# A change to a kernel

A Trainium2 kernel in Tile. Each change is traced through the code before it is run; then its result is given, and at the end why.

## The inputs

From the reference program:

~~~python
D_MODEL = 1024
BATCH = 1
SEQ = 2048
DEPTH = 1
N_META = 16
D_MIX = D_MODEL
CONV_WIDTH = D_MIX // 4
HG_WIDTH = D_MIX // 2
HG_HEAD_DIM = 128
HG_HEADS = HG_WIDTH // HG_HEAD_DIM
POOL_WIDTH = D_MIX - CONV_WIDTH - HG_WIDTH
POOL_WINDOWS = (2, 4, 8, 16)
POOL_GROUPS = len(POOL_WINDOWS)
POOL_GROUP_DIM = POOL_WIDTH // POOL_GROUPS
SHORT_CONV_K = 3
FFN_CONV_K = 3
D_FF = 2816
CHUNK = 64
D_IN = 3 * CONV_WIDTH + 4 * HG_WIDTH + POOL_WIDTH
ALPHA = (2 * DEPTH) ** 0.25
BETA = (8 * DEPTH) ** -0.25
LN_EPS = 1e-5
RMS_EPS = 1e-6
F_FLOOR = 1e-30
SPLIT_SIZES = (CONV_WIDTH,) * 3 + (HG_WIDTH,) * 4 + (POOL_WIDTH,)
SPLIT_IDX = tuple(int(s) for s in np.cumsum(SPLIT_SIZES)[:-1])
kernel_name = "hymba_conv_hgrn2_pool_deepnorm"
_first_inputs = setup_inputs
_narrow_inputs = setup_inputs
~~~

The reference program's inputs, by name, type and shape:

~~~text
x: float32 [1, 2048, 1024]
meta_tokens: float32 [16, 1024]
hg_lower_bounds: float32 [1, 512]
w_in: float32 [1, 1024, 3072]
w_conv: float32 [1, 256, 3]
w_pool: float32 [1, 4, 64, 64]
pool_scale: float32 [1, 256]
hg_norm_g: float32 [1, 128]
w_o: float32 [1, 1024, 1024]
ln1_g: float32 [1, 1024]
ln1_b: float32 [1, 1024]
w_up: float32 [1, 1024, 5632]
w_ffn_conv: float32 [1, 5632, 3]
b_ffn_conv: float32 [1, 5632]
w_down: float32 [1, 2816, 1024]
ln2_g: float32 [1, 1024]
ln2_b: float32 [1, 1024]
~~~

## The kernel

This version passes the check below.

~~~python
import math
from collections import deque
from contextlib import ExitStack
import concourse.bass as bass
import concourse.tile as tile
from concourse import mybir
from concourse.masks import make_identity
F32 = mybir.dt.float32
F32R = mybir.dt.float32r
U32 = mybir.dt.uint32
AF = mybir.ActivationFunctionType
ALU = mybir.AluOpType
PSUM = bass.MemoryType.PSUM
DRAM = bass.MemoryType.DRAM
P = 128
D = 1024
KT = D // P
SEQ = 2048
NM = 16
TOT = SEQ + NM
NB = 4
TB = SEQ // NB
TT = TB // P
WC = NM + TB
FF = 2816
FT = FF // P
NH = 4
HG = NH * P
T_CB, T_CC, T_CV, T_Q, T_F, T_PV = 0, 2, 4, 6, 10, 14
POOL_WINDOWS = (2, 4, 8, 16)
LEVELS = (2, 4, 8, 16, 32, 64)
ALPHA = 2.0 ** 0.25
LN_EPS = 1e-5
RMS_EPS = 1e-6
F_FLOOR = 1e-30
WORK = 9
AHEAD = 1000
BEHIND = 300
PACE = 1.1
def bcast_rows(row, n):
    return bass.AP(row.tensor, row.offset, [[0, n], row.ap[-1]])
class Common:
    def __init__(self, ctx, tc):
        self.tc, self.nc = tc, tc.nc
        nc = self.nc
        self.const = ctx.enter_context(tc.tile_pool(name="const", bufs=1))
        self.act = ctx.enter_context(tc.tile_pool(name="act", bufs=1))
        self.wpool = ctx.enter_context(tc.tile_pool(name="w", bufs=3))
        self.rows = ctx.enter_context(tc.tile_pool(name="rows", bufs=5))
        self.small = ctx.enter_context(tc.tile_pool(name="small", bufs=2))
        self.ps = ctx.enter_context(tc.tile_pool(name="ps", bufs=8, space=PSUM))
        self.ident = self.const.tile([P, P], F32, name="ident")
        make_identity(nc, self.ident)
        self.eps = self.const.tile([P, 2], F32, name="eps")
        nc.vector.memset(self.eps[:, 0:1], LN_EPS)
        nc.vector.memset(self.eps[:, 1:2], RMS_EPS)
        self.xT_hi = [self.act.tile([P, WC], F32R, name=f"xhi{k}") for k in range(KT)]
        self.xT_lo = [self.act.tile([P, WC], F32R, name=f"xlo{k}") for k in range(KT)]
        self.cat_hi = [self.act.tile([P, WC], F32R, name=f"chi{k}") for k in range(KT)]
        self.cat_lo = [self.act.tile([P, WC], F32R, name=f"clo{k}") for k in range(KT)]
    def bank(self):
        return self.ps.tile([P, 512], F32, tag="bank", name="bank")
    def row_tile(self):
        return self.rows.tile([P, D], F32, tag="row", name="row")
    def split(self, hi, lo, src):
        self.nc.scalar.copy(hi, src)
        self.nc.vector.tensor_sub(lo, src, hi.bitcast(F32))
    def mm3(self, out, a_hi, a_lo, b_hi, b_lo, first, last):
        mm = self.nc.tensor.matmul
        mm(out, lhsT=a_hi, rhs=b_hi, start=first, stop=False)
        mm(out, lhsT=a_hi, rhs=b_lo, start=False, stop=False)
        mm(out, lhsT=a_lo, rhs=b_hi, start=False, stop=last)
    def load_unit(self, src):
        with self.tc.high_priority(offset=AHEAD):
            raw = self.wpool.tile([P, 1024], F32, tag="w_raw", name="w_raw")
            self.nc.sync.dma_start(raw, src)
        for g in range(2):
            with self.tc.high_priority(offset=AHEAD):
                hi = self.wpool.tile([P, 512], F32R, tag="w_hi", name="w_hi")
                lo = self.wpool.tile([P, 512], F32R, tag="w_lo", name="w_lo")
                self.split(hi, lo, raw[:, g * 512:(g + 1) * 512])
            yield g, hi, lo
    def cols_proj(self, unit, pieces):
        banks = [self.bank() for _ in pieces]
        for g, hi, lo in self.load_unit(unit):
            for (c, n), u in zip(pieces, banks):
                for k in range(4 * g, 4 * g + 4):
                    kc = slice((k % 4) * P, (k % 4 + 1) * P)
                    self.mm3(u[:, 0:n], hi[:, kc], lo[:, kc], self.xT_hi[k][:, c:c + n],
                             self.xT_lo[k][:, c:c + n], k == 0, k == KT - 1)
            yield
        return [(u, c, n) for (c, n), u in zip(pieces, banks)]
    def rows_proj(self, a_hi, a_lo, units, tiles, fill=None):
        banks = [self.bank() for _ in tiles]
        kt = len(a_hi)
        if fill:
            next(fill)
        for kk in range(kt // 2):
            for g, hi, lo in self.load_unit(units[kk]):
                k = 2 * kk + g
                if fill:
                    next(fill, None)
                for (c, n), u in zip(tiles, banks):
                    self.mm3(u[0:n], a_hi[k][:, c:c + n], a_lo[k][:, c:c + n], hi, lo, k == 0, k == kt - 1)
                yield
        return [(u, c, n) for (c, n), u in zip(tiles, banks)]
    def take_columns(self, src, first):
        for k in range(KT):
            if k % 2 == 0:
                raw = self.row_tile().rearrange("p (k c) -> p k c", k=2)
                self.nc.scalar.dma_start(raw, src[:, k:k + 2, :])
            if k == 0 and first is not None:
                early = self.small.tile([P, KT * NM], F32, tag="early", name="early", bufs=1)
                self.nc.scalar.dma_start(early, first)
            self.split(self.xT_hi[k][:, NM:], self.xT_lo[k][:, NM:], raw[:, k % 2, :])
            if first is not None:
                self.split(self.xT_hi[k][:, 0:NM], self.xT_lo[k][:, 0:NM], early[:, k * NM:(k + 1) * NM])
            yield
    def transpose_rows(self, src, t0, n, c0):
        nc = self.nc
        r = min(n, P)
        for k in range(KT):
            if k % 2 == 0:
                xs = self.row_tile().rearrange("p (t c) -> p t c", t=TT)
                nc.scalar.dma_start(
                    xs[0:r, 0:n // r, :], src[t0:t0 + n, k * P:(k + 2) * P].rearrange("(t p) c -> p t c", p=r))
            pt = self.bank()
            for t in range(n // r):
                nc.tensor.transpose(
                    pt[:, t * r:(t + 1) * r], xs[0:r, t, (k % 2) * P:(k % 2 + 1) * P], self.ident[0:r, 0:r])
            self.split(self.xT_hi[k][:, c0:c0 + n], self.xT_lo[k][:, c0:c0 + n], pt[:, 0:n])
            yield
    def load_norm(self, g, b):
        self.g_sb = self.const.tile([P, D], F32, tag="ln_g", name="ln_g")
        self.nc.gpsimd.dma_start(self.g_sb, bcast_rows(g, P))
        self.b_sb = self.const.tile([P, D], F32, tag="ln_b", name="ln_b")
        self.nc.gpsimd.dma_start(self.b_sb, bcast_rows(b, P))
    def layer_norm(self, tiles, n):
        with self.tc.high_priority(offset=-BEHIND):
            self.norm_rows(tiles, n)
    def norm_rows(self, tiles, n):
        nc = self.nc
        mv = self.small.tile([P, TT, 2], F32, tag="ln_mv", name="ln_mv")
        for t, r in enumerate(tiles):
            st = self.small.tile([P, 2, 6], F32, tag="ln_st", name="ln_st")
            for h in range(2):
                nc.vector.bn_stats(st[:n, h, :], r[:n, h * 512:(h + 1) * 512])
            nc.vector.bn_aggr(mv[:n, t, :], st[:n])
        rs = self.small.tile([P, TT], F32, tag="ln_rs", name="ln_rs")
        nc.scalar.activation(rs[:n, :len(tiles)], mv[:n, :len(tiles), 1], AF.Sqrt, bias=self.eps[:n, 0:1])
        nc.vector.reciprocal(rs[:n, :len(tiles)], rs[:n, :len(tiles)])
        for t, r in enumerate(tiles):
            nc.vector.scalar_tensor_tensor(r[:n], in0=r[:n], scalar=mv[:n, t, 0:1], in1=self.g_sb[:n],
                                           op0=ALU.subtract, op1=ALU.mult)
            nc.vector.scalar_tensor_tensor(r[:n], in0=r[:n], scalar=rs[:n, t:t + 1], in1=self.b_sb[:n],
                                           op0=ALU.mult, op1=ALU.add)
class Mixers:
    def __init__(self, ctx, cm, lower, w_feat, w_rows, w_conv, w_pool, pool_scale, norm_g, w_o, x, xT, meta,
                 metaT, ln1, x1):
        self.cm, self.nc = cm, cm.nc
        nc, tc = cm.nc, cm.tc
        self.x, self.xT, self.meta, self.metaT, self.ln1, self.x1 = x, xT, meta, metaT, ln1, x1
        self.key_eng = nc.gpsimd
        self.pooled = []
        self.w_feat, self.w_rows, self.w_o = w_feat, w_rows, w_o
        cpool = ctx.enter_context(tc.tile_pool(name="m_const", bufs=1))
        self.ipool = ctx.enter_context(tc.tile_pool(name="m_i", bufs=5))
        self.hpool = ctx.enter_context(tc.tile_pool(name="m_h", bufs=1))
        self.ng = cpool.tile([P, P], F32, name="ng")
        nc.gpsimd.dma_start(self.ng, bcast_rows(norm_g, P))
        self.ctaps = cpool.tile([P, 2, 3], F32, name="ctaps")
        nc.gpsimd.dma_start(self.ctaps, w_conv.rearrange("(j p) k -> p j k", p=P))
        self.pscale = cpool.tile([P, 2], F32, name="pscale")
        nc.gpsimd.dma_start(self.pscale, pool_scale.rearrange("o (j p) -> p (o j)", p=P))
        self.wp = cpool.tile([P, 2, P], F32, name="wp")
        nc.vector.memset(self.wp, 0.0)
        for m in range(2):
            for h in range(2):
                nc.gpsimd.dma_start(self.wp[h * 64:(h + 1) * 64, m, h * 64:(h + 1) * 64], w_pool[2 * m + h])
        self.lower_bounds(cpool, lower)
        self.level_masks(cpool)
        self.cnt = cpool.tile([P, 2, NM], F32, name="cnt")
        for m in range(2):
            nc.gpsimd.iota(self.cnt[:, m, :], pattern=[[1, NM]], base=1, channel_multiplier=0,
                           allow_small_or_imprecise_dtypes=True)
            for h in range(2):
                hs = slice(h * 64, (h + 1) * 64)
                nc.vector.tensor_scalar_min(self.cnt[hs, m, :], self.cnt[hs, m, :],
                                            float(POOL_WINDOWS[2 * m + h]))
        nc.vector.reciprocal(self.cnt, self.cnt)
        self.a_buf = [cpool.tile([P, TT, P], F32, name=f"a{i}") for i in range(2)]
        self.a_meta = cpool.tile([NM, NM], F32, name="a_meta")
        for t in self.a_buf + [self.a_meta]:
            nc.vector.memset(t, 0.0)
        self.inv = cpool.tile([P, WC], F32, name="inv")
        nc.vector.memset(self.inv, 1.0)
        self.state = [cpool.tile([P, P], F32, name=f"state{h}") for h in range(NH)]
        self.chalo = [cpool.tile([P, 2], F32, name=f"chalo{m}") for m in range(2)]
        self.phalo = [cpool.tile([P, NM], F32, name=f"phalo{m}") for m in range(2)]
    def lower_bounds(self, pool, lower):
        nc = self.nc
        depth = lower.shape[0]
        z = pool.tile([P, NH, depth], F32, name="lb_z")
        for l in range(depth):
            nc.gpsimd.dma_start(z[:, :, l], lower[l:l + 1, :].rearrange("o (h p) -> p (o h)", p=P))
        m = pool.tile([P, NH], F32, name="lb_m")
        nc.vector.tensor_reduce(m, z, axis=mybir.AxisListType.X, op=ALU.max)
        for l in range(depth):
            nc.vector.tensor_sub(z[:, :, l], z[:, :, l], m)
        nc.scalar.activation(z, z, AF.Exp)
        nc.vector.tensor_reduce(m, z, axis=mybir.AxisListType.X, op=ALU.add)
        nc.vector.reciprocal(m, m)
        p0 = pool.tile([P, NH], F32, name="lb_p0")
        nc.vector.tensor_mul(p0, z[:, :, 0], m)
        self.lb = pool.tile([P, NH], F32, name="lb")
        nc.vector.tensor_sub(self.lb, p0, p0)
        self.oml = pool.tile([P, NH], F32, name="oml")
        nc.vector.tensor_scalar(self.oml, self.lb, -1.0, 1.0, op0=ALU.mult, op1=ALU.add)
        self.noml = pool.tile([P, NH], F32, name="noml")
        nc.vector.tensor_scalar(self.noml, self.oml, -1.0, None, op0=ALU.mult)
    def level_masks(self, pool):
        nc = self.nc
        self.masks = {}
        for h in (1, 2, 4, 8, 16):
            mk = pool.tile([P, P], F32, name=f"mask{h}")
            nc.gpsimd.memset(mk, 1.0)
            a = P // (2 * h)
            if h > 1:
                v = mk.rearrange("p (a u s) -> p a u s", u=2, s=h)
                nc.gpsimd.memset(v[:, :, 0, :], 0.0)
                t, pat = v[:, :, 1, :], [[1, a], [0, h]]
                tests = [(ALU.is_ge, 0, -2 * h, 1), (ALU.is_gt, h, 2 * h, -1)]
                for op, base, step, sign in tests:
                    nc.gpsimd.affine_select(out=t, in_=t, compare_op=op, fill=0.0, base=base,
                                            pattern=[[step, a], [0, h]], channel_multiplier=sign)
            else:
                v = mk.rearrange("p (a u) -> p a u", u=2)
                tests = [(0, ALU.is_equal, 0, -2, 1), (1, ALU.is_ge, 0, -2, 1), (1, ALU.is_ge, 1, 2, -1)]
                for u, op, base, step, sign in tests:
                    nc.gpsimd.affine_select(out=v[:, :, u], in_=v[:, :, u], compare_op=op, fill=0.0, base=base,
                                            pattern=[[step, a]], channel_multiplier=sign)
            self.masks[h] = mk.bitcast(U32)
    def row_tiles(self, b):
        return ([(0, NM)] if b == 0 else []) + [(NM + t * P, P) for t in range(TT)]
    def col_pieces(self, b):
        return [(0, WC // 2), (WC // 2, WC // 2)] if b == 0 else [(NM, TB)]
    def span(self, b):
        return slice(0 if b == 0 else NM, WC)
    def cols(self, b, i):
        return self.cm.cols_proj(self.w_feat[i], self.col_pieces(b))
    def values(self, b, fill):
        vals = []
        for u, c, n in (yield from self.cm.rows_proj(self.cm.xT_hi, self.cm.xT_lo, self.w_rows[0],
                                                     self.row_tiles(b), fill)):
            t = self.ipool.tile([P, HG], F32, tag="val", name="val")
            self.nc.scalar.copy(t[0:n], u[0:n])
            vals.append(t)
        return vals
    def gates(self, b, gates):
        for u, c, n in (yield from self.cm.rows_proj(self.cm.xT_hi, self.cm.xT_lo, self.w_rows[1],
                                                     self.row_tiles(b))):
            t = self.ipool.tile([P, HG], F32, tag="gate", name="gate")
            self.nc.scalar.activation(t[0:n], u[0:n], AF.Sigmoid)
            self.nc.vector.tensor_mul(t[0:n], t[0:n], u[0:n])
            tv = t.rearrange("p (h e) -> p h e", h=NH)
            self.nc.gpsimd.tensor_mul(tv[0:n], tv[0:n], self.ng[0:n].unsqueeze(1).to_broadcast([n, NH, P]))
            gates.append(t)
    def wide(self, tag, bufs):
        return self.hpool.tile([P, WC], F32, tag=tag, name=tag, bufs=bufs)
    def head_inputs(self, b, h):
        nc, s = self.nc, self.span(b)
        sig = self.wide("work", WORK)
        for u, c, n in (yield from self.cols(b, T_F + h)):
            nc.scalar.activation(sig[:, c:c + n], u[:, 0:n], AF.Sigmoid)
        pre = self.wide("pre", 2)
        nc.vector.tensor_scalar(pre[:, s], sig[:, s], self.oml[:, h:h + 1], self.lb[:, h:h + 1],
                                op0=ALU.mult, op1=ALU.add)
        nc.vector.tensor_scalar_max(pre[:, s], pre[:, s], F_FLOOR)
        k = self.wide("k", 2)
        nc.vector.tensor_scalar(k[:, s], sig[:, s], 1.0, self.noml[:, h:h + 1], op0=ALU.subtract, op1=ALU.mult)
        q = self.wide("q", 2)
        for u, c, n in (yield from self.cols(b, T_Q + h)):
            nc.scalar.mul(q[:, c:c + n], u[:, 0:n], P ** -0.5)
        return q, k, pre
    def head(self, b, h, q, k, pre, vals, gates, sums, outs):
        nc, cm, s, bank = self.nc, self.cm, self.span(b), self.cm.bank
        mm = nc.tensor.matmul
        def runs(t, w, sl):
            return t[:, sl].rearrange("p (a u s) -> p a u s", u=2, s=w)
        post = self.wide("work", WORK)
        prep, postp, invp = (runs(t, 1, s) for t in (pre, post, self.inv))
        nc.gpsimd.memset(postp[:, :, 1, :], 1.0)
        nc.scalar.copy(postp[:, :, 0, :], prep[:, :, 1, :])
        nc.vector.reciprocal(invp[:, :, 0, :], prep[:, :, 1, :])
        kB, qB = self.wide("work", WORK), self.wide("work", WORK)
        self.key_eng.tensor_mul(kB[:, s], k[:, s], post[:, s])
        nc.vector.tensor_mul(qB[:, s], q[:, s], self.inv[:, s])
        nc.vector.tensor_mul(prep[:, :, 1, :], prep[:, :, 1, :], prep[:, :, 0, :])
        yield 2
        A, Am = self.a_buf[h % 2], self.a_meta
        main = [NM + t * P for t in range(TT)]
        def level(w, ka, qa):
            pt = bank()
            for t, c in enumerate(main):
                mm(pt[:, t * P:(t + 1) * P], lhsT=ka[:, c:c + P], rhs=qa[:, c:c + P], start=True, stop=True)
            nc.vector.copy_predicated(A, self.masks[w].unsqueeze(1).to_broadcast([P, TT, P]),
                                      pt.rearrange("p (t c) -> p t c", t=TT))
            if b == 0 and w < NM:
                pm = bank()
                mm(pm[0:NM, 0:NM], lhsT=ka[:, 0:NM], rhs=qa[:, 0:NM], start=True, stop=True)
                nc.vector.copy_predicated(Am, self.masks[w][0:NM, 0:NM], pm[0:NM, 0:NM])
        def level_wide(w, M):
            pt = bank()
            starts = range(0, P, 2 * w)
            for t, c in enumerate(main):
                for o in starts:
                    mm(pt[o:o + w, t * P + o + w:t * P + o + 2 * w],
                       lhsT=M[:, c + o:c + o + w], rhs=M[:, c + o + w:c + o + 2 * w], start=True, stop=True)
            ptv = pt.rearrange("p (t c) -> p t c", t=TT)
            for o in starts:
                nc.vector.tensor_copy(A[o:o + w, :, o + w:o + 2 * w], ptv[o:o + w, :, o + w:o + 2 * w])
        level(1, kB, qB)
        for w in LEVELS:
            sl = slice(0 if b == 0 and w < NM else NM, WC)
            M = self.wide("work", WORK)
            Mv, kv, qv, prev, postv = (runs(t, w, sl) for t in (M, k, q, pre, post))
            end = [P, prev.shape[1], w]
            self.key_eng.tensor_mul(Mv[:, :, 0, :], kv[:, :, 0, :], postv[:, :, 0, :])
            self.key_eng.tensor_mul(postv[:, :, 0, :], postv[:, :, 0, :],
                                    prev[:, :, 1, w - 1:w].to_broadcast(end))
            nc.vector.tensor_mul(Mv[:, :, 1, :], qv[:, :, 1, :], prev[:, :, 1, :])
            nc.vector.tensor_mul(prev[:, :, 1, :], prev[:, :, 1, :], prev[:, :, 0, w - 1:w].to_broadcast(end))
            yield 1
            if w < 32:
                level(w, M, M)
            else:
                level_wide(w, M)
        qG, kG = self.wide("work", WORK), self.wide("work", WORK)
        self.key_eng.tensor_mul(kG[:, s], k[:, s], post[:, s])
        nc.vector.tensor_mul(qG[:, NM:], q[:, NM:], pre[:, NM:])
        yield 1
        hc = slice(h * P, (h + 1) * P)
        state = self.state[h]
        ogm = None
        if b == 0:
            pm = bank()
            nc.tensor.transpose(pm[0:NM, 0:P], kG[:, 0:NM], cm.ident)
            km = self.hpool.tile([P, P], F32, tag="km", name="km")
            nc.scalar.copy(km[0:NM], pm[0:NM, 0:P])
        pt = bank()
        for t, c in enumerate(main):
            nc.tensor.transpose(pt[:, t * P:(t + 1) * P], kG[:, c:c + P], cm.ident)
        kT = self.hpool.tile([P, TT * P], F32, tag="kT", name="kT")
        nc.scalar.copy(kT, pt)
        yield 1
        if b == 0:
            pm = bank()
            mm(pm[:, 0:P], lhsT=km[0:NM], rhs=vals[0][0:NM, hc], start=True, stop=True)
            nc.vector.tensor_copy(state, pm[:, 0:P])
        vt = [v[:, hc] for v in vals[-TT:]]
        pk = bank()
        for t in range(TT):
            mm(pk[:, t * P:(t + 1) * P], lhsT=kT[:, t * P:(t + 1) * P], rhs=vt[t], start=True, stop=True)
        st = self.hpool.tile([P, TT, P], F32, tag="st", name="st")
        nc.scalar.copy(st[:, 0, :], state)
        for t in range(TT):
            nc.vector.scalar_tensor_tensor(
                st[:, t + 1, :] if t + 1 < TT else state, in0=st[:, t, :],
                scalar=pre[:, main[t] + P - 1:main[t] + P], in1=pk[:, t * P:(t + 1) * P],
                op0=ALU.mult, op1=ALU.add)
        yield 1
        gt = [g[:, hc] for g in gates[-TT:]]
        assert len(gt) == TT
        if b == 0:
            pm = bank()
            mm(pm[0:NM, 0:P], lhsT=Am, rhs=vals[0][0:NM, hc], start=True, stop=True)
            ogm = self.hpool.tile([P, P], F32, tag="ogm", name="ogm", bufs=NH)
            sq = self.hpool.tile([P, P], F32, tag="sq", name="sq")
            nc.scalar.activation(sq[0:NM], pm[0:NM, 0:P], AF.Square, accum_out=sums[0:NM, h, TT:TT + 1])
            nc.vector.tensor_mul(ogm[0:NM], pm[0:NM, 0:P], gates[0][0:NM, hc])
        po = bank()
        for t, c in enumerate(main):
            ot = po[:, t * P:(t + 1) * P]
            mm(ot, lhsT=qG[:, c:c + P], rhs=st[:, t, :], start=True, stop=False)
            mm(ot, lhsT=A[:, t, :], rhs=vt[t], start=False, stop=True)
        og = self.hpool.tile([P, TT, P], F32, tag="og", name="og", bufs=NH)
        for t in range(TT):
            sq = self.hpool.tile([P, P], F32, tag="sq", name="sq")
            nc.scalar.activation(sq, po[:, t * P:(t + 1) * P], AF.Square, accum_out=sums[:, h, t:t + 1])
            nc.vector.tensor_mul(og[:, t, :], po[:, t * P:(t + 1) * P], gt[t])
        outs.append((og, ogm))
    def finish(self, b, outs, sums):
        nc, cm = self.nc, self.cm
        rs = self.hpool.tile([P, NH, TT + 1], F32, tag="rs", name="rs", bufs=2)
        nc.scalar.activation(rs, sums, AF.Sqrt, scale=1.0 / P, bias=cm.eps[:, 1:2])
        nc.vector.reciprocal(rs, rs)
        yield 4
        for h, (og, ogm) in enumerate(outs):
            hi, lo = cm.cat_hi[2 + h], cm.cat_lo[2 + h]
            nc.vector.tensor_mul(og, og, rs[:, h, 0:TT].unsqueeze(2).to_broadcast([P, TT, P]))
            pt = cm.bank()
            for t in range(TT):
                nc.tensor.transpose(pt[:, t * P:(t + 1) * P], og[:, t, :], cm.ident)
            cm.split(hi[:, NM:], lo[:, NM:], pt)
            if b == 0:
                nc.vector.tensor_scalar(ogm[0:NM], ogm[0:NM], rs[0:NM, h, TT:TT + 1], None, op0=ALU.mult)
                pm = cm.bank()
                nc.tensor.transpose(pm[:, 0:NM], ogm[0:NM], cm.ident[0:NM, 0:NM])
                cm.split(hi[:, 0:NM], lo[:, 0:NM], pm[:, 0:NM])
            yield 1
    def conv_tile(self, b, m):
        nc, cm, s = self.nc, self.cm, self.span(b)
        taps, halo = self.ctaps, self.chalo[m]
        cc = self.wide("cp", 4)
        for u, c, n in (yield from self.cols(b, T_CC + m)):
            nc.scalar.copy(cc[:, c:c + n], u[:, 0:n])
        for u, c, n in (yield from self.cols(b, T_CV + m)):
            nc.vector.tensor_mul(cc[:, c:c + n], cc[:, c:c + n], u[:, 0:n])
        y = self.wide("cp", 4)
        nc.scalar.mul(y[:, s], cc[:, s], taps[:, m, 2:3])
        for d in (1, 2):
            nc.vector.scalar_tensor_tensor(
                y[:, s.start + d:], in0=cc[:, s.start:WC - d], scalar=taps[:, m, 2 - d:3 - d],
                in1=y[:, s.start + d:], op0=ALU.mult, op1=ALU.add)
        if b > 0:
            nc.vector.scalar_tensor_tensor(y[:, NM:NM + 1], in0=halo[:, 1:2], scalar=taps[:, m, 1:2],
                                           in1=y[:, NM:NM + 1], op0=ALU.mult, op1=ALU.add)
            nc.vector.scalar_tensor_tensor(y[:, NM:NM + 2], in0=halo, scalar=taps[:, m, 0:1],
                                           in1=y[:, NM:NM + 2], op0=ALU.mult, op1=ALU.add)
        nc.gpsimd.tensor_copy(halo, cc[:, WC - 2:WC])
        for u, c, n in (yield from self.cols(b, T_CB + m)):
            nc.vector.tensor_mul(y[:, c:c + n], y[:, c:c + n], u[:, 0:n])
        cm.split(cm.cat_hi[m][:, s], cm.cat_lo[m][:, s], y[:, s])
    def pool_tile(self, b, m):
        nc, cm, s = self.nc, self.cm, self.span(b)
        H, W = NM, NM + WC
        def buf(name):
            return self.hpool.tile([P, W], F32, tag="cp", name=name, bufs=4)
        v = buf("pv")
        if b == 0:
            nc.gpsimd.memset(v[:, 0:H], 0.0)
            start = 0
        else:
            nc.gpsimd.tensor_copy(v[:, H:2 * H], self.phalo[m])
            start = H
        for u, c, n in (yield from self.cols(b, T_PV + m)):
            nc.scalar.copy(v[:, H + c:H + c + n], u[:, 0:n])
        nc.gpsimd.tensor_copy(self.phalo[m], v[:, W - H:W])
        d = buf("pd")
        prev, width = v, 1
        for gi, win in enumerate(POOL_WINDOWS[:2 * m + 2]):
            start += width
            hs = slice(0 if gi <= 2 * m else 64, P)
            cur = buf("pw")
            nc.gpsimd.tensor_add(cur[hs, start:W], prev[hs, start:W], prev[hs, start - width:W - width])
            if gi >= 2 * m:
                r = slice((gi - 2 * m) * 64, (gi - 2 * m + 1) * 64)
                nc.vector.scalar_tensor_tensor(
                    d[r, s], in0=cur[r, H + s.start:W], scalar=1.0 / win, in1=v[r, H + s.start:W],
                    op0=ALU.mult, op1=ALU.subtract)
                if b == 0:
                    nc.vector.tensor_mul(d[r, 0:NM], cur[r, H:H + NM], self.cnt[r, m, :])
                    nc.vector.tensor_sub(d[r, 0:NM], d[r, 0:NM], v[r, H:H + NM])
            prev, width = cur, win
        self.pooled.append((b, m, d))
    def pool_maps(self):
        nc, cm = self.nc, self.cm
        for b, m, d in self.pooled:
            for c, n in self.col_pieces(b):
                u = cm.bank()
                nc.tensor.matmul(u[:, 0:n], lhsT=self.wp[:, m, :], rhs=d[:, c:c + n], start=True, stop=True)
                hi = cm.cat_hi[6 + m][:, c:c + n]
                nc.scalar.mul(hi, u[:, 0:n], self.pscale[:, m:m + 1])
                nc.vector.scalar_tensor_tensor(
                    cm.cat_lo[6 + m][:, c:c + n], in0=u[:, 0:n], scalar=self.pscale[:, m:m + 1],
                    in1=hi.bitcast(F32), op0=ALU.mult, op1=ALU.subtract)
        self.pooled.clear()
    def out_proj(self, b, half, res):
        nc, cm = self.nc, self.cm
        tiles = self.row_tiles(b)
        if half == 0:
            for c, n in tiles:
                r = cm.row_tile()
                t0 = b * TB + c - NM
                nc.scalar.dma_start(r[0:n], self.meta if n == NM else self.x[t0:t0 + n, :])
                res.append(r)
        nn = slice(half * 512, (half + 1) * 512)
        prod = yield from cm.rows_proj(cm.cat_hi, cm.cat_lo, self.w_o[half], tiles)
        for (u, c, n), r in zip(prod, res):
            nc.vector.scalar_tensor_tensor(r[0:n, nn], in0=r[0:n, nn], scalar=ALPHA, in1=u[0:n],
                                           op0=ALU.mult, op1=ALU.add)
        if half == 1:
            if b == 0:
                cm.layer_norm(res[:1], NM)
            cm.layer_norm(res[-TT:], P)
            for (c, n), r in zip(tiles, res):
                nc.scalar.dma_start(self.x1[b * TB + c:b * TB + c + n, :], r[0:n])
    def run(self, pending):
        cm = self.cm
        for b in range(NB):
            fill = cm.take_columns(self.xT[b], self.metaT if b == 0 else None)
            sums = self.hpool.tile([P, NH, TT + 1], F32, tag="sums", name="sums", bufs=2)
            self.nc.gpsimd.memset(sums, 1.0)
            outs, gates, res = [], [], []
            vals = yield from self.values(b, fill)
            self.pool_maps()
            for h in range(NH):
                q, k, pre = yield from self.head_inputs(b, h)
                pending.append(self.head(b, h, q, k, pre, vals, gates, sums, outs))
                if h == 0:
                    if b == 0:
                        cm.load_norm(*self.ln1)
                    yield from self.gates(b, gates)
                if h == 1 and b > 0:
                    yield from self.out_proj(b - 1, 0, res)
                if h == 2 and b > 0:
                    yield from self.out_proj(b - 1, 1, res)
            pending.append(self.finish(b, outs, sums))
            yield from self.conv_tile(b, 0)
            yield from self.conv_tile(b, 1)
            yield from self.pool_tile(b, 0)
            yield from self.pool_tile(b, 1)
    def run_last(self):
        res = []
        for half in range(2):
            yield from self.out_proj(NB - 1, half, res)
class Ffn:
    def __init__(self, ctx, cm, x1, w_up, w_conv, b_conv, w_down, out):
        self.cm, self.nc = cm, cm.nc
        nc, tc = cm.nc, cm.tc
        self.x1, self.out = x1, out
        self.w_up, self.w_dn = w_up, w_down
        pool = ctx.enter_context(tc.tile_pool(name="f_const", bufs=1, reuse_waits="tile"))
        self.ypool = ctx.enter_context(tc.tile_pool(name="f_y", bufs=4, reuse_waits="tile"))
        self.taps = pool.tile([P, 2 * FT, 3], F32, name="f_taps")
        nc.gpsimd.dma_start(self.taps, w_conv.rearrange("(j p) k -> p j k", p=P))
        self.bias = pool.tile([P, 2 * FT], F32, name="f_bias")
        nc.gpsimd.dma_start(self.bias, b_conv.rearrange("o (j p) -> p (o j)", p=P))
        self.halo = pool.tile([P, 2 * FT, 2], F32, name="f_halo")
        own = FT - KT
        self.hi = [pool.tile([P, TB], F32R, name=f"ahi{j}") for j in range(own)]
        self.lo = [pool.tile([P, TB], F32R, name=f"alo{j}") for j in range(own)]
        self.hi += [t[:, 0:TB] for t in cm.cat_hi]
        self.lo += [t[:, 0:TB] for t in cm.cat_lo]
    def tap(self, y, u, j, i):
        self.nc.vector.scalar_tensor_tensor(y, in0=u, scalar=self.taps[:, j, i:i + 1], in1=y,
                                            op0=ALU.mult, op1=ALU.add)
    def newest(self, y, u, j):
        self.nc.scalar.activation(y, u, AF.Identity, bias=self.bias[:, j:j + 1], scale=self.taps[:, j, 2:3])
    def conv(self, y, u, j, prev):
        n = y.shape[1]
        self.newest(y, u, j)
        self.tap(y[:, 1:n], u[:, 0:n - 1], j, 1)
        self.tap(y[:, 2:n], u[:, 0:n - 2], j, 0)
        self.tap(y[:, 0:1], prev[:, 1:2], j, 1)
        self.tap(y[:, 0:2], prev, j, 0)
    def up_tile(self, b, j):
        cm = self.cm
        h = TB // 2
        pieces = [(NM - 2, h + 2), (NM + h, h)] if b == 0 else [(NM, TB)]
        y = self.ypool.tile([P, TB], F32, tag="y", name="y")
        halo = self.halo[:, j, :]
        prod = yield from cm.cols_proj(self.w_up[j], pieces)
        if b == 0:
            ua, ub = prod[0][0], prod[1][0]
            self.newest(y[:, 0:h], ua[:, 2:h + 2], j)
            self.tap(y[:, 0:h], ua[:, 1:h + 1], j, 1)
            self.tap(y[:, 0:h], ua[:, 0:h], j, 0)
            self.conv(y[:, h:], ub[:, 0:h], j, ua[:, h:h + 2])
            self.nc.vector.tensor_copy(halo, ub[:, h - 2:h])
        else:
            u = prod[0][0]
            self.conv(y, u, j, halo)
            if b < NB - 1:
                self.nc.vector.tensor_copy(halo, u[:, TB - 2:TB])
        return y
    def up(self, b):
        for j in range(FT):
            yg = yield from self.up_tile(b, j)
            self.nc.scalar.activation(yg, yg, AF.Silu)
            yv = yield from self.up_tile(b, FT + j)
            self.nc.vector.tensor_mul(yv, yg, yv)
            self.cm.split(self.hi[j], self.lo[j], yv)
    def down(self, b):
        nc, cm = self.nc, self.cm
        t0 = b * TB
        res = []
        for t in range(TT):
            r = cm.row_tile()
            nc.scalar.dma_start(r, self.x1[NM + t0 + t * P:NM + t0 + (t + 1) * P, :])
            res.append(r)
        groups = [(0, range(TT)), (1, range(TT))] if b + 1 < NB else \
            [(0, range(TT)), (1, range(0, TT // 2)), (1, range(TT // 2, TT))]
        for half, rows in groups:
            nn = slice(half * 512, (half + 1) * 512)
            prod = yield from cm.rows_proj(self.hi, self.lo, self.w_dn[half], [(t * P, P) for t in rows])
            for t, (u, c, n) in zip(rows, prod):
                nc.vector.scalar_tensor_tensor(res[t][:, nn], in0=res[t][:, nn], scalar=ALPHA, in1=u,
                                               op0=ALU.mult, op1=ALU.add)
            if half == 1:
                cm.layer_norm([res[t] for t in rows], P)
                for t in rows:
                    nc.scalar.dma_start(self.out[t0 + t * P:t0 + (t + 1) * P, :], res[t])
def load_tokens(cm, x1, b):
    if b == 0:
        yield from cm.transpose_rows(x1, NM - 2, 2, NM - 2)
    yield from cm.transpose_rows(x1, NM + b * TB, TB, NM)
def drive(main, pending):
    credit = 0.0
    for _ in main:
        credit = credit + PACE if pending else 0.0
        while pending and credit > 0:
            try:
                credit -= next(pending[0])
            except StopIteration:
                pending.popleft()
def finish_all(pending):
    for g in pending:
        for _ in g:
            pass
    pending.clear()
def hybrid_layer_kernel(tc, x, xT, meta_tokens, metaT, hg_lower_bounds, w_feat, w_rows, w_conv, w_pool, pool_scale,
                        hg_norm_g, w_o, ln1_g, ln1_b, w_up, w_ffn_conv, b_ffn_conv, w_down, ln2_g, ln2_b, out):
    nc = tc.nc
    with ExitStack() as ctx:
        dpool = ctx.enter_context(tc.tile_pool(name="dram", bufs=1, space=DRAM))
        x1 = dpool.tile([TOT, D], F32, name="x1")
        ctx.enter_context(tc.manual_schedule(engines={nc.tensor.engine}))
        cm = Common(ctx, tc)
        pending = deque()
        with ExitStack() as mctx:
            mix = Mixers(mctx, cm, hg_lower_bounds, w_feat, w_rows, w_conv[0], w_pool[0], pool_scale, hg_norm_g,
                         w_o, x[0], xT, meta_tokens, metaT, (ln1_g, ln1_b), x1)
            drive(mix.run(pending), pending)
            drive(load_tokens(cm, x1, 0), pending)
            finish_all(pending)
            mix.pool_maps()
        ffn = Ffn(ctx, cm, x1, w_up, w_ffn_conv[0], b_ffn_conv, w_down, out[0])
        drive(mix.run_last(), pending)
        cm.load_norm(ln2_g, ln2_b)
        for b in range(NB):
            drive(ffn.up(b), pending)
            if b + 1 < NB:
                drive(load_tokens(cm, x1, b + 1), pending)
            drive(ffn.down(b), pending)
_OUTS = [((1, SEQ, D), 'float32')]
def lay_out(x, meta_tokens, hg_lower_bounds, w_in, w_conv, w_pool, pool_scale, hg_norm_g, w_o, ln1_g, ln1_b,
            w_up, w_ffn_conv, b_ffn_conv, w_down, ln2_g, ln2_b):
    def cols(w, tiles):
        return w.reshape(KT, P, tiles, P).transpose(2, 1, 0, 3).reshape(tiles, P, KT * P)
    def rows(w):
        return w.reshape(-1, 2, P, w.shape[1] // 512, 512).transpose(3, 0, 2, 1, 4).reshape(
            w.shape[1] // 512, -1, P, 1024)
    w = w_in[0]
    feat = cols(w, w.shape[1] // P)
    return {
        'x': x, 'xT': x[0].reshape(NB, TB, KT, P).transpose(0, 3, 2, 1),
        'meta_tokens': meta_tokens, 'metaT': meta_tokens.reshape(NM, KT, P).transpose(2, 1, 0).reshape(P, KT * NM),
        'hg_lower_bounds': hg_lower_bounds,
        'w_feat': feat[list(range(14)) + [22, 23]], 'w_rows': rows(w[:, 1792:2816]),
        'w_conv': w_conv, 'w_pool': w_pool, 'pool_scale': pool_scale, 'hg_norm_g': hg_norm_g,
        'w_o': rows(w_o[0]), 'ln1_g': ln1_g, 'ln1_b': ln1_b, 'w_up': cols(w_up[0], 2 * FT),
        'w_ffn_conv': w_ffn_conv, 'b_ffn_conv': b_ffn_conv, 'w_down': rows(w_down[0]),
        'ln2_g': ln2_g, 'ln2_b': ln2_b,
    }
def kernel(**inputs):
    import numpy as np
    import concourse.bacc as bacc
    from concourse.bass_utils import run_bass_kernel_spmd
    nc = bacc.Bacc("TRN2", target_bir_lowering=False, num_devices=1)
    arrays, args = {}, []
    for name, a in lay_out(**{n: np.asarray(v) for n, v in inputs.items()}).items():
        a = np.ascontiguousarray(a)
        arrays[f"in_{name}_dram"] = a
        args.append(nc.dram_tensor(f"in_{name}_dram", a.shape, mybir.dt.from_np(a.dtype), kind="ExternalInput").ap())
    for i, (shape, dtype) in enumerate(_OUTS):
        dt = mybir.dt.from_np(np.dtype(dtype))
        args.append(nc.dram_tensor(f"out_{i}_dram", shape, dt, kind="ExternalOutput").ap())
    with tile.TileContext(nc) as tc:
        hybrid_layer_kernel(tc, *args)
    r = run_bass_kernel_spmd(nc, [arrays], core_ids=[0])
    got = tuple(r.results[0][f"out_{i}_dram"] for i in range(len(_OUTS)))
    return got[0]
~~~

## The check

Each version is built for the chip and then run in the instruction-level simulator with its race detector on. The run must end, and the outputs must be finite and agree with the reference within bounds. A version can fail by a data race, a semaphore race, a deadlock, NaN or inf, wrong values, a read of memory that it has not written, or a refusal by the build. The simulator fills memory that was never written with NaN and refuses most reads of bytes that still belong to an earlier tile. Tile gives a tile its slot at its first write; tiles of one tag take their slots in the order in which the code first writes them, while other ready work may be reordered; a deadlock over slots is found when the kernel is built.

## Change 1, to the kernel above

~~~diff
--- before.py
+++ after.py
@@ -36,7 +36,7 @@
 WORK = 9
 AHEAD = 1000
 BEHIND = 300
-PACE = 1.1
+PACE = 1.2
 def bcast_rows(row, n):
     return bass.AP(row.tensor, row.offset, [[0, n], row.ap[-1]])
 class Common:
@@ -503,7 +503,6 @@
             self.nc.gpsimd.memset(sums, 1.0)
             outs, gates, res = [], [], []
             vals = yield from self.values(b, fill)
-            self.pool_maps()
             for h in range(NH):
                 q, k, pre = yield from self.head_inputs(b, h)
                 pending.append(self.head(b, h, q, k, pre, vals, gates, sums, outs))
@@ -516,10 +515,11 @@
                 if h == 2 and b > 0:
                     yield from self.out_proj(b - 1, 1, res)
             pending.append(self.finish(b, outs, sums))
+            yield from self.pool_tile(b, 0)
+            yield from self.pool_tile(b, 1)
             yield from self.conv_tile(b, 0)
             yield from self.conv_tile(b, 1)
-            yield from self.pool_tile(b, 0)
-            yield from self.pool_tile(b, 1)
+            self.pool_maps()
     def run_last(self):
         res = []
         for half in range(2):
@@ -634,7 +634,6 @@
             drive(mix.run(pending), pending)
             drive(load_tokens(cm, x1, 0), pending)
             finish_all(pending)
-            mix.pool_maps()
         ffn = Ffn(ctx, cm, x1, w_up, w_ffn_conv[0], b_ffn_conv, w_down, out[0])
         drive(mix.run_last(), pending)
         cm.load_norm(ln2_g, ln2_b)
~~~

### Trace

1. Hunks in order.
- `PACE` 1.1 to 1.2: alters how `drive` interleaves `pending` generators (`head`, `finish`) with the main stream; touches tags "work", "pre", "k", "q", "val", "gate", "og", "sums", "bank", and `cat_hi/lo[2..5]`.
- `self.pool_maps()` removed after `values`: `cat_hi/lo[6,7]` of block b-1 are no longer written there.
- `pool_tile` before `conv_tile`, `pool_maps()` at the end of each block: tag "cp" (bufs=4), banks, `cat[0,1,6,7]`, `phalo`, `chalo`.
- The final `mix.pool_maps()` removed.

2. Data flow of `cat[6,7]`. `pool_maps` at the end of block b writes `cm.cat_hi[6 + m]`. `out_proj(b, ...)` reads it in block b+1 at h=1 and h=2, or in `run_last` for b=3. Block b+1 overwrites it only at its own end, after those reads. Block 3's `pooled` is flushed inside `run`, so the removed final call would find an empty list. The values are right if the build goes through.

3. Tag "cp" first writes, new order, one block. `pool_tile(b,0)`: `v0` (1), `d = buf("pd")` is created before `cur` but first written after it. `POOL_WINDOWS[:2]`: gi=0 writes `pw` (2), then `d0` (3) since `gi >= 0`; gi=1 writes `pw` (4). `pool_tile(b,1)`: `v1` (5); gi=0 `pw_a` (6), gi=1 `pw_b` (7), gi=2 `pw_c` (8), then `d1` (9), gi=3 `pw_d` (10). Then `cc0`, `y0`, `cc1`, `y1`. `d0` and `d1` are read only by the matmuls in `pool_maps`.

4. Does the pool phase fit in four slots? After `pool_tile(b,0)` only `d0` stays live. `v1` lives until the last write of `d1`. At gi=1: d0, v1, pw_a, pw_b = 4. `pw_c` needs pw_a freed, which happens once pw_b is written: d0, v1, pw_b, pw_c = 4. `d1` needs a slot: pw_b's only reader is the `tensor_add` into pw_c, so it frees: d0, v1, pw_c, d1 = 4. `pw_d` is then written by `tensor_add(cur[hs...], prev[hs...])` with `prev` = pw_c. Live: d0, v1 (read again at gi=3 in `in1=v[r, ...]`), pw_c (input of this add), d1 (written again at gi=3). `pw_d` is a fifth tile. It needs `d0` released.

5. A count of five against `bufs=4` in passing code has to be resolved. The old order has the same sequence of pool tiles, with `d0` read by `pool_maps` after `values(b+1)`. There, `pw_d` waits on the `d0` matmul. Under `tc.manual_schedule(engines={nc.tensor.engine})` the PE stream is taken to follow program order, and the Trainium skill, page "PSUM — Partial Sum Buffer", states matmuls start and complete in program order. Before the `d0` matmul the PE runs only `values(b+1)` and pending head work. These need `xT`, weights, banks, "val" and the heads' own tiles ("work" and the like), none of which depends on `pw_d` or a "cp" slot: the `T_PV` banks were already evacuated into `v1`. Only the tensor engine is pinned, so the other engines' work may be ordered around the stalled add. The `d0` matmul runs, frees the slot, `pw_d` is written, `d1` completes, and its matmul follows. The old code passes by this release.

6. The same wait in the new order. The `d0` matmul now stands behind the matmuls of `conv_tile(b,0)` and `conv_tile(b,1)`. Those evacuate through `nc.scalar.copy(cc[:, c:c + n], u[:, 0:n])`, the first write of `cc0`, tag "cp". First writes of one tag follow code order, so `cc0` comes after `pw_d`; besides, all four slots are held (d0, v1, pw_c, d1). No conv bank can be released: CC banks wait for `cc`, CV banks are read in `tensor_mul(cc, cc, u)`, CB banks in `tensor_mul(y, y, u)`.

7. Can the PE reach `pool_maps` without evacuation? Block 0: `col_pieces` gives 2 pieces, each `cols` takes 2 banks; six `cols` calls need 12 banks against `bufs=8`. After CC0, CV0, CB0, CC1 hold 8 banks at most, CV1's matmul waits for a bank. Cycle: CV1 matmul waits for a bank, the bank waits for `cc0`, `cc0` waits behind `pw_d`, `pw_d` waits for `d0`'s release, which needs the `pool_maps` matmul behind CV1 on the PE. For b=1..3 the six banks plus one for `pool_maps` would be 7 of 8, but block 0 comes first.

8. `PACE`. Per block the pending work costs about 4×11 + 8 = 52 credits; faster pacing drains it earlier. `head` h=0 reaches `assert len(gt) == TT` after 11 credits, about 10 main yields at 1.2; `gates(0)` has 8 yields (4 units × 2) and appends its tiles on resumption before the 9th, by which at most about 10.8 credits are granted, with 9.6 after the 8th. The assert holds narrowly. `finish(b)` drains during the 16 pool and conv yields, well after `out_proj(b-1,1)`.

9. Removed blocks carry no manual waits; `phalo` and `chalo` keep write-then-read order across blocks. No new operand or space appears.

10. Weighing: the data flow and pacing close. The cycle of step 7 among "cp" slots, PSUM banks and the fixed PE order arises in block 0 on every schedule. The expected result is a slot deadlock reported when the kernel is built.

Verdict before the run: it deadlocks (chance of passing: 7 in 100).

### Result

The version deadlocked.

~~~text
DeadlockException: Deadlock detected!
Tile sums_4305 (needed by I-4306, InstMemset from kernel.py::503) is waiting for a slot of tag 'sums' (without tag= or offset=, a tile's tag is its name) of pool 'm_h' (bufs=2); all of that tag's slots are held by sums_204, sums_2237.
Tile ln_g_8517 (needed by I-8518, InstDMACopy from kernel.py::135) is waiting for a slot of tag 'ln_g' (without tag= or offset=, a tile's tag is its name) of pool 'const' (bufs=1); all of that tag's slots are held by ln_g_554.
Tile ln_b_8519 (needed by I-8520, InstDMACopy from kernel.py::137) is waiting for a slot of tag 'ln_b' (without tag= or offset=, a tile's tag is its name) of pool 'const' (bufs=1); all of that tag's slots are held by ln_b_556.
Tile row_2991 (needed by I-2992, InstDMACopy from kernel.py::485) is waiting for a slot of tag 'row' (without tag= or offset=, a tile's tag is its name) of pool 'rows' (bufs=5); all of that tag's slots are held by row_2243, row_2287, row_2362, row_2433, row_2989.
Tile pw_1634 (needed by I-1635, InstTensorTensor from kernel.py::455) is waiting for a slot of tag 'cp' of pool 'm_h' (bufs=4); all of that tag's slots are held by pd_1520, pd_1624, pv_1531, pw_1629.
Tile work_2278 (needed by I-2279, InstTensorTensor from kernel.py::328) is waiting for a slot of tag 'work' (without tag= or offset=, a tile's tag is its name) of pool 'm_h' (bufs=9); all of that tag's slots are held by work_1823, work_1984, work_1988, work_1989, work_2064, work_2078, work_2120, work_2173, work_2212.
Tile bank_1956 (needed by I-1957, InstMatmult from kernel.py::376) is waiting for a slot of tag 'bank' (without tag= or offset=, a tile's tag is its name) of pool 'ps' (bufs=8); all of that tag's slots are held by bank_1640, bank_1641, bank_1730, bank_1731, bank_1834, bank_1835, bank_1924, bank_1925.
[cut]
~~~

## Trying a fix

Steps 4 to 7 found this: `pw_1634` waits for a `cp` slot held by `pd_1520`, `pd_1624`, `pv_1531` and `pw_1629`, while eight banks are held. The PE stops at `bank_1956`, from line 376, likely a head's matmul rather than CV1's. The map of `pd_1520` must precede the conv projections.

~~~diff
--- before.py
+++ after.py
@@ -518,7 +518,7 @@
             yield from self.pool_tile(b, 0)
             yield from self.pool_tile(b, 1)
+            self.pool_maps()
             yield from self.conv_tile(b, 0)
             yield from self.conv_tile(b, 1)
-            self.pool_maps()
     def run_last(self):
         res = []
~~~

The matmuls on `d` of m=0 now stand ahead of every conv matmul, so they release the slot for the last `pw`; that completes the second `d`, whose map follows, and `cc` gets its slot afterwards. `out_proj(b - 1, ...)` has already read `cat_hi[6 + m]`. The new risks are up to four map banks beside waiting Q banks of a head, and `PACE` at 1.2, where at most 10.8 credits stay below the 11 that reach the assert. Both look bearable. Chance of passing: 86 in 100.

The patched version passed the check.

The run confirms that mapping the first `d` ahead of the convolutions breaks the cycle and that `PACE = 1.2` builds; it was not run on a chip. The patch cures the fault. It gives up the maps at the block's end, so conv matmuls stand behind the map of the second `d`. A fifth "cp" buffer is another place to mend, its space untested. `bank_1956` is certainly a head's, the `lhsT=Am` matmul.

## Why change 1 failed

The rule comes from the code and the message: a slot returns only after its tile's last use has run, and first writes of one tag keep their code order. The `pool_maps` matmuls are first writes of "bank" tiles, so they cannot pass the blocked one. The passing kernel had the same five-tile peak, but nothing between the stalled add and `pool_maps` needed "cp".

On a chip. The build stops while the instructions are being ordered, so no program exists and nothing reaches a chip.

The trace in hindsight. Steps 4 and 6 decided it, with step 7's count of the conv banks.

Step 7, "CV1's matmul waits for a bank", is false. The blocked matmul is I-1957, the `lhsT=Am` matmul of a pending `head`, by the credit count h=2 at CC1's first yield (19 × 1.2 = 22.8, above 22).

Step 8, "`finish(b)` drains during the 16 pool and conv yields", is false for block 0. After head 1 is queued, block 0 has 24 yields, or 28.8 credits against 33 + 8 = 41, so head 3 and `finish` spill into block 1. The patched version passed with that spill.

Step 5 assumed that `manual_schedule` pins PE program order. The deadlock does not test this, because the code order of first writes in tag "bank" alone keeps the `pool_maps` matmul behind the blocked one. Step 3, "`d0` and `d1` are read only by the matmuls in `pool_maps`", misses the in-place `tensor_sub(d[r, 0:NM], d[r, 0:NM], ...)` of block 0, which does not change the count. Step 5, "the PE runs only `values(b+1)` and pending head work", leaves out block 3 of the passing kernel, where the transposes of `load_tokens` and the rest of `pending` stand before the last `pool_maps`; they need no "cp" slot either. Step 7's "7 of 8" for b=1..3 was not tested, since the patched version moves the maps ahead of the convolutions.

To carry over. When a change moves the last use of a pooled tile later, behind work it cannot overtake, count the tag's live tiles at their peak against `bufs`. Then check whether the work now ahead of that reader needs the same tag, whether directly or, as here, to release its PSUM banks, counting the block with the most banks and any interleaved generators.
